# A change to a kernel

A Trainium2 kernel in Tile for eight cores. Each change is traced through the code before it is run; then its result is given, and at the end why.

## The inputs

From the reference program:

~~~python
D_MODEL = 1024
BATCH = 1
SEQ = 256
DEPTH = 2
N_META = 16
N_MIXERS = 2
POOL_WINDOWS = (2, 4, 8, 16)
N_POOL_GROUPS = len(POOL_WINDOWS)
POOL_GROUP = D_MODEL // N_POOL_GROUPS
DIFF_HEAD_DIM = 64
DIFF_HEADS = D_MODEL // (2 * DIFF_HEAD_DIM)
D_FF = 256 * ((8 * D_MODEL // 3 + 255) // 256)
Q_BLOCK = 128
EPS = 1e-6
N_POOL_LAYERS = (DEPTH + 1) // 2
N_ATTN_LAYERS = DEPTH // 2
kernel_name = 'hybrid_pool_diffattn_macaron'
_drawn_inputs = setup_float32
def setup_float32(seed: int = 0) -> dict:
    key = jax.random.key(0)
    ks = jax.random.split(key, 20)
    f32 = jnp.float32
    nrm = lambda k, s, sc: jax.random.normal(k, s, f32) * sc
    gain = lambda k, s: 1.0 + 0.02 * jax.random.normal(k, s, f32)
    NP, NA = N_POOL_LAYERS, N_ATTN_LAYERS
    return {
        'x': jax.random.normal(ks[0], (BATCH, SEQ, D_MODEL), f32),
        'meta_tokens': nrm(ks[1], (N_META, D_MODEL), 1.0),
        'ffn_norm_pre': gain(ks[2], (DEPTH, 2, D_MODEL)),
        'ffn_norm_post': gain(ks[3], (DEPTH, 2, D_MODEL)),
        'ffn_w1': nrm(ks[4], (DEPTH, 2, D_MODEL, D_FF), D_MODEL ** -0.5),
        'ffn_w3': nrm(ks[5], (DEPTH, 2, D_MODEL, D_FF), D_MODEL ** -0.5),
        'ffn_w2': nrm(ks[6], (DEPTH, 2, D_FF, D_MODEL), D_FF ** -0.5),
        'mix_norm_pre': gain(ks[7], (DEPTH, D_MODEL)),
        'mix_norm_post': gain(ks[8], (DEPTH, D_MODEL)),
        'pool_w': nrm(ks[9], (NP, N_POOL_GROUPS, POOL_GROUP, POOL_GROUP), POOL_GROUP ** -0.5),
        'pool_b': nrm(ks[10], (NP, N_POOL_GROUPS, POOL_GROUP), 0.01),
        'pool_scale': 1.0 + 0.1 * jax.random.normal(ks[11], (NP, D_MODEL), f32),
        'attn_w_qkv': nrm(ks[12], (NA, D_MODEL, 3 * D_MODEL), D_MODEL ** -0.5),
        'attn_w_o': nrm(ks[13], (NA, D_MODEL, D_MODEL), D_MODEL ** -0.5),
        'attn_lambda_q1': nrm(ks[14], (NA, DIFF_HEAD_DIM), 0.1),
        'attn_lambda_k1': nrm(ks[15], (NA, DIFF_HEAD_DIM), 0.1),
        'attn_lambda_q2': nrm(ks[16], (NA, DIFF_HEAD_DIM), 0.1),
        'attn_lambda_k2': nrm(ks[17], (NA, DIFF_HEAD_DIM), 0.1),
        'attn_subln': gain(ks[18], (NA, 2 * DIFF_HEAD_DIM)),
    }
def setup_float32(seed=0):
    import zlib
    import numpy as np
    out = dict(_drawn_inputs(seed))
    spreads = {}
    factors = {'ffn_norm_post': 3.119,
     'attn_lambda_q1': 200.0,
     'attn_subln': 200.0,
     'mix_norm_pre': 3.01,
     'mix_norm_post': 3.499}
    for name, (base, spread) in spreads.items():
        noise = np.random.default_rng([zlib.crc32(name.encode()), seed]).standard_normal(out[name].shape)
        drawn = base * np.exp(spread * noise) if base else spread * noise
        out[name] = __import__('jax').numpy.asarray(drawn.astype(out[name].dtype))
    for name, factor in factors.items():
        out[name] = (out[name] * factor).astype(out[name].dtype)
    return out
def setup_inputs():
    return {k: jnp.asarray(v).astype(jnp.bfloat16) for k, v in setup_float32(0).items()}
~~~

## The kernel

This version passes the check below. Parts that the changes do not touch are left out, as marked.

~~~python
import math
import concourse.bass as bass
from concourse import mybir
BF = mybir.dt.bfloat16
FP = mybir.dt.float32
HF = mybir.dt.float16
I32 = mybir.dt.int32
ALU = mybir.AluOpType
ACTF = mybir.ActivationFunctionType
AX = mybir.AxisListType
D = 1024
FF = 352
MT = (128, 128, 96)
EPS = 1e-6
HALO = 15
W_OF = (18, 16)
T0_OF = (0, 144)
LAM_INIT = 0.8 - 0.6 * math.exp(-0.3)
PRE, POST, MPRE, MPOST, PB, PS, SUB = 0, 32, 64, 80, 96, 104, 112
WINS = (2, 4, 8, 16)
OWNPR = 0.25
PRIO = (
    (0.25, 0.25, 0.5, 0.25, 0.5, 0.25, 0.25, 0.25, 2.0, 2.0),
    (1.0, 0.25, 1.0, 0.25, 0.5, 0.0, 0.25, 1.5, 1.0, 1.0),
)
UVPEN = 0.25
def input_shard_spec():
    c8 = ("core_a", "core_b", "hbm")
    return {
        "ffn_w1": (None, None, None, c8),
        "ffn_w3": (None, None, None, c8),
        "ffn_w2": (None, None, c8, None),
        "attn_w_o": (None, c8, None),
    }
def kernel(tc, ins, outs):
# ... lines 36 to 38 left out
    nc.scalar.preload_act_table_set("natural_log_exp_and_others")
    with tc.sbuf_pool(name="cst", bufs=1) as cst, tc.sbuf_pool(
        name="wts", bufs=1
    ) as wts, tc.sbuf_pool(name="xch", bufs=1) as xch, tc.sbuf_pool(
        name="wrk", bufs=2
    ) as wrk, tc.psum_pool(name="ps", bufs=2) as ps, tc.tile_pool(
        name="dr", bufs=1, space=bass.MemoryType.DRAM
    ) as dr:
        x0 = wts.tile([128, D], BF, name="x0")
        x1 = wts.tile([128, D], BF, name="x1")
        xm = wts.tile([16, D], BF, name="xm")
        nc.sync.dma_start(out=x0[:], in_=ins["x"][0, 0:128, :])
        vpre = wts.tile([32, 128], BF, name="vpre")
# ... lines 52 to 55 left out
        def load_ffn(i, j):
            w1 = wts.tile([128, 8, FF], BF, name=f"w1_{i}{j}", tag="w1", bufs=3)
            w3 = wts.tile([128, 8, FF], BF, name=f"w3_{i}{j}", tag="w3", bufs=3)
            w2 = wts.tile([128, 3, D], BF, name=f"w2_{i}{j}", tag="w2", bufs=3)
# ... lines 60 to 62 left out
            for wt, st in ((w1, s1), (w3, s3)):
                kc = 1 if i + j else 2
                for k in range(0, 8, kc):
                    pending.append((wt[:, k : k + kc, :], st[:, k : k + kc, :]))
            for m, ms in enumerate(MT):
                cc_ = 512 if i + j else 1024
                for c in range(0, D, cc_):
                    pending.append((w2[0:ms, m, c : c + cc_], s2[m * 128 : m * 128 + ms, c : c + cc_]))
            W1[i, j], W3[i, j], W2[i, j] = w1, w3, w2
        def pump(after=None, n=1):
            for _ in range(n):
                if not pending:
                    return
                o, i = pending.pop(0)
                d = nc.sync.dma_start(out=o, in_=i)
                if after is not None:
                    tc.add_manual_dep(d.ins, after.ins.name, mybir.DependencyInfo(mybir.DependencyClass.Sync, mybir.DependencyReason.DATA), reason="load pacing")
# ... lines 80 to 82 left out
        pw = wts.tile([128, 8, 256], BF, name="pw")
# ... lines 84 to 87 left out
        wqkv = wts.tile([128, 8, 3, 128], BF, name="wqkv")
# ... lines 89 to 93 left out
        wo = wts.tile([128, D], BF, name="wo")
        pending.append((wo[:], ins["attn_w_o"][0]))
        load_ffn(1, 1)
        o1024 = cst.tile([128, 128], BF, name="o1024")
        nc.vector.memset(o1024[:], 1.0 / 1024)
        ones_f = cst.tile([128, 296], FP, name="ones_f")
        nc.vector.memset(ones_f[:], 1.0)
        idf = cst.tile([128, 128], FP, name="idf")
        nc.gpsimd.affine_select(out=idf[:], in_=ones_f[:, 0:128], pattern=[[-1, 128]], compare_op=ALU.is_equal, fill=0.0, base=0, channel_multiplier=1)
        id_h = cst.tile([128, 128], HF, name="id_h")
        nc.vector.tensor_copy(id_h[:], idf[:])
        id_b = cst.tile([128, 128], BF, name="id_b")
        nc.vector.tensor_copy(id_b[:], idf[:])
        band = cst.tile([128, 296], BF, name="band")
        nc.gpsimd.affine_select(out=band[:], in_=ones_f[:], pattern=[[-1, 296]], compare_op=ALU.is_equal, fill=0.0, base=31, channel_multiplier=1)
        o128 = cst.tile([128, 128], BF, name="o128")
        nc.vector.memset(o128[:], 1.0 / 128)
        zer = cst.tile([128, 64], FP, name="zer")
        nc.vector.memset(zer[:], 0.0)
        tri = cst.tile([128, 64], FP, name="tri")
# ... lines 114 to 116 left out
        tri_b = cst.tile([128, 64], BF, name="tri_b")
        nc.vector.tensor_copy(tri_b[:], tri[:])
        stk = cst.tile([128, 64], FP, name="stk")
        nc.vector.tensor_add(stk[:], idf[:, 0:64], idf[:, 64:128])
        iot = cst.tile([128, 144], FP, name="iot")
        nc.gpsimd.iota(iot[:], pattern=[[1, 144]], base=1, channel_multiplier=0, allow_small_or_imprecise_dtypes=True)
        vec = wts.tile([81, 128], BF, name="vec")
# ... lines 124 to 129 left out
        pbr = wts.tile([128, D], BF, name="pbr")
        nc.gpsimd.memset(pbr[:], 0.0)
        nc.gpsimd.dma_start(out=pbr[0:1, :], in_=ins["pool_b"].rearrange("a g p -> a (g p)"))
        lamv = wts.tile([1, 4, 64], BF, name="lamv")
        for i, nm in enumerate(("q1", "k1", "q2", "k2")):
# ... lines 135 to 137 left out
        SEL = (("am", 0, 0), ("a0", 0, 16), ("b1", 1, 144))
        for nm, g, base in SEL:
            sel[nm] = cst.tile([128, W_OF[g]], BF, name="sel_" + nm)
        cntA = cst.tile([128, 18], FP, name="cntA")
        invA = cst.tile([128, 4, 18], FP, name="invA")
        inv = [cst.tile([128, 8, w], HF, name=f"inv{g}") for g, w in enumerate(W_OF)]
        for i, w in enumerate(WINS):
            nc.gpsimd.memset(inv[1][:, 2 * i : 2 * i + 2, :], 1.0 / w)
        gv = cst.tile([128, 113], FP, name="gv")
        psg = cst.tile([128, 8], FP, name="psg")
        oneb = cst.tile([128, 32], BF, name="oneb")
        nc.vector.memset(oneb[:], 1.0)
        epst = cst.tile([128, 1], FP, name="epst")
        nc.vector.memset(epst[:], EPS)
        def gb(col, w):
            return gv[:, col : col + 8].unsqueeze(2).to_broadcast([128, 8, w])
        sgn = cst.tile([128, 1], FP, name="sgn")
        nc.vector.memset(sgn[0:64, :], 1.0)
        SLOTS = {"UV": 3, "O": 3, "F": 2}
# ... lines 157 to 159 left out
        HOP = {"P": 0.19, "A": 0.14, "D": 0.14}
        def arrival(t, g):
            t = max(t + 0.5, free_t["X"]) + 0.0456 * W_OF[g]
            free_t["X"] = t
            return t + 0.33
        threads = []
        class Thread:
            def __init__(self, gen, prio):
                self.gen, self.prio, self.done, self.value = gen, prio, False, None
                self.req = next(gen)
                threads.append(self)
            def resume(self, v):
                try:
                    self.req = self.gen.send(v)
                except StopIteration as e:
                    self.done, self.value = True, e.value
                    threads.remove(self)
        class Event:
            done, value = False, 0.0
        gains_done = Event()
        def release(tag, t, n=1):
            slots[tag] += n
            slot_t[tag] = max(slot_t[tag], t)
        def keep_warm(t):
            tag = next((x for x in ("F", "O", "UV") if slots[x] and slot_t[x] < t - 0.3), None)
            if tag is None:
                return
            n = int((t - max(free_t["P"], slot_t[tag]) - 0.1) * 0.9 / 0.066)
            if n < 2:
                return
            wm = ps.tile([128, 128], FP, name="wm", tag=tag, bufs=SLOTS[tag])
            for _ in range(min(n, 70)):
                nc.tensor.matmul(wm[:], o1024[:], o1024[:], start=True, stop=True)
        def run():
            while threads:
                best = None
                for th in sorted(threads, key=lambda x: x.prio):
                    r = th.req
                    if r[0] == "join":
                        if r[1].done:
                            best = (th, r[1].value)
                            break
                    elif r[0] == "alloc":
                        if slots[r[1]] >= r[2]:
                            slots[r[1]] -= r[2]
                            best = (th, slot_t[r[1]])
                            break
                if best is None:
                    ops = [th for th in threads if th.req[0] in free_t]
                    assert ops, [(th.req, th.prio) for th in threads]
                    th = min(ops, key=lambda x: max(x.req[2], free_t[x.req[0]]) + 0.3 * x.prio + (x.req[3] if len(x.req) > 3 else 0.0))
                    e, d, dep = th.req[:3]
                    t = max(dep, free_t[e])
                    if e == "P":
                        keep_warm(t)
                    free_t[e] = t + d
                    best = (th, t + d + HOP[e])
                best[0].resume(best[1])
        h = {}
        def own(g, t):
            w = W_OF[g]
            t = yield ("D", 0.17, t)
            for nm, gg, base in SEL:
                if gg == g:
                    nc.vector.tensor_copy(sel[nm][:], band[:, bass.ds(pid * W_OF[g] + (31 + T0_OF[g] - base), w)])
            yield ("alloc", "F", 1)
            t = yield ("P", 0.5, t)
            hp = ps.tile([128, 8, w], FP, name="hp", tag="F", bufs=2)
            srcs = ((xm, sel["am"], 16), (x0, sel["a0"], 128)) if g == 0 else ((x1, sel["b1"], 128),)
            for n, (xt, st, k) in enumerate(srcs):
                for ft in range(8):
                    nc.tensor.matmul(hp[:, ft, :], xt[0:k, ft * 128 : ft * 128 + 128], st[0:k, :], start=(n == 0 and ft == 0), stop=(n == len(srcs) - 1), skip_group_check=True)
            t = yield ("D", 0.22, t)
            ht = xch.tile([128, 8, w], FP, name=f"h0_{g}")
            nc.vector.tensor_copy(ht[:], hp[:])
            release("F", t)
            h[g] = ht
        def gains(t):
            yield ("alloc", "F", 1)
            t = yield ("P", 0.1, t)
            vps = ps.tile([128, 113], BF, name="vps", tag="F", bufs=2)
            nc.tensor.transpose(vps[:, 0:32], vpre[:], id_b[0:32, 0:32])
            t = yield ("D", 0.15, t)
            nc.vector.tensor_copy(gv[:, 0:32], vps[:, 0:32])
            release("F", t)
            gains_done.done, gains_done.value = True, t
        def gains2(t):
            yield ("alloc", "F", 1)
            t = yield ("P", 0.1, t)
            vps = ps.tile([128, 113], BF, name="vps", tag="F", bufs=2)
            nc.tensor.transpose(vps[:, 0:81], vec[:], id_b[0:81, 0:81])
            t = yield ("D", 0.15, t)
            nc.vector.tensor_copy(gv[:, 32:113], vps[:, 0:81])
            release("F", t)
            t = yield ("D", 0.08, t)
            nc.vector.tensor_scalar(gv[:, 32:64], gv[:, 32:64], 0.5, None, ALU.mult)
            nc.vector.tensor_scalar(gv[:, 112:113], gv[:, 112:113], 1.0 - LAM_INIT, None, ALU.mult)
            t = yield ("D", 0.08, t)
            nc.vector.tensor_mul(psg[:], gv[:, PS : PS + 8], gv[:, MPOST : MPOST + 8])
        def counts(t):
            t = yield ("D", 0.5, t)
            nc.vector.tensor_copy(cntA[:], iot[:, bass.ds(pid * 18, 18)])
            for i, w in enumerate(WINS):
                nc.vector.tensor_scalar(invA[:, i, :], cntA[:], float(w), None, ALU.min)
            t = yield ("D", 0.5, t)
            nc.vector.reciprocal(invA[:], invA[:])
            t = yield ("D", 0.2, t)
            nc.vector.tensor_copy(inv[0][:].rearrange("p (i c) w -> p i c w", c=2), invA[:].unsqueeze(2).to_broadcast([128, 4, 2, 18]))
        def lam(t):
            t = yield ("D", 0.2, t)
            lp = cst.tile([1, 2, 64], FP, name="lp")
            nc.vector.tensor_mul(lp[:], lamv[:, 0:3:2, :], lamv[:, 1:4:2, :])
            t = yield ("D", 0.2, t)
            ld = cst.tile([1, 2], FP, name="ld")
            nc.vector.tensor_reduce(ld[:], lp[:], AX.X, ALU.add)
            t = yield ("A", 0.1, t)
            le = cst.tile([1, 2], FP, name="le")
            nc.scalar.activation(le[:], ld[:], ACTF.Exp)
            t = yield ("D", 0.07, t)
            l1 = cst.tile([1, 1], FP, name="l1")
            nc.vector.tensor_sub(l1[:], le[:, 1:2], le[:, 0:1])
            t = yield ("D", 0.07, t)
            nl = cst.tile([1, 1], FP, name="nl")
            nc.vector.tensor_scalar(nl[:], l1[:], -LAM_INIT, None, ALU.add)
            yield ("alloc", "F", 1)
            t = yield ("P", 0.05, t)
            lps = ps.tile([128, 1], FP, name="lps", tag="F", bufs=2)
            nc.tensor.matmul(lps[:], ones_f[0:1, 0:128], nl[:], start=True, stop=True)
            t = yield ("D", 0.07, t)
            nc.vector.tensor_copy(sgn[64:128, :], lps[64:128, :])
            release("F", t)
        hnT = {}
        def first(g, x, t):
            n = 8 * W_OF[g]
            if g not in hnT:
                hnT[g] = xch.tile([128, 8, n], HF, name=f"hn0_{g}")
            o = hnT[g]
            xt, k, off = ((xm, 16, 0), (x0, 128, 16), (x1, 128, 0))[x]
            ss = wrk.tile([128, 1], FP, name="ss", tag=f"ss{x}", bufs=1)
            junk = wrk.tile([128, D], BF, name="junk", tag=f"junk{min(x, 1)}", bufs=1)
            if x == 0:
                t = yield ("D", 1.1, t)
                nc.vector.scalar_tensor_tensor(junk[0:k, :], xt[0:k, :], 1.0, xt[0:k, :], ALU.mult, ALU.mult, accum_out=ss[0:k, :])
            else:
                t = yield ("A", 1.05, t)
                nc.scalar.activation(junk[0:k, :], xt[0:k, :], ACTF.Square, accum_out=ss[0:k, :])
            l = wrk.tile([128, 1], FP, name="rs_l", tag=f"n1l{x}", bufs=1)
            t = yield ("A", 0.19, t)
            nc.scalar.activation(l[0:k, :], ss[0:k, :], ACTF.Ln, bias=epst[0:k, :], scale=1.0 / D)
            t = yield ("A", 0.1, t)
            nc.scalar.activation(l[0:k, :], l[0:k, :], ACTF.Exp, scale=-0.5)
            t = yield ("D", 0.4, t)
            xn = wrk.tile([128, D], HF, name="xn", tag=f"xn{min(x, 1)}", bufs=1)
            nc.vector.tensor_scalar(xn[0:k, :], xt[0:k, :], l[0:k, 0:1], None, ALU.mult)
            if x == 0:
                ta = yield ("alloc", "UV", 1)
                t = yield ("P", 0.25, max(t, ta))
                tp = ps.tile([128, 8, k], HF, name="tp", tag="UV", bufs=3)
                for ft in range(8):
                    nc.tensor.transpose(tp[:, ft, :], xn[0:k, ft * 128 : ft * 128 + 128], id_h[0:k, 0:k])
                tg = yield ("join", gains_done)
# ... lines 321 to 325 left out
            for f0, f1 in ((0, 5), (5, 8)) if x == 1 else ((0, 8),):
                tg_ = "O" if x == 2 else "UV"
                ta = yield ("alloc", tg_, 1)
                tp = ps.tile([128, 8, k], HF, name="tp", tag=tg_, bufs=3)
# ... lines 330 to 347 left out
        def hn_k(g, kt):
            t = hnT[g]
            if len(t.shape) == 3:
                return t[:, kt, :]
            return t[:, :, kt, :]
        NSEM = 24
        cnt = [0]
        bufs = {}
        shared = []
        for st in range(5):
            for g in range(2):
                w = W_OF[g]
                r = xch.tile([128, 8, 8, w], BF, name=f"a2r_{st}{g}")
                bufs["r", st, g] = r
                shared.append(r[:])
        for st in range(4):
            for g in range(2):
                w = W_OF[g]
                bufs["m", st, g] = xch.tile([128, 8, w], HF, name=f"agm_{st}{g}")
                e = xch.tile([128, 8, 8, w], HF, name=f"age_{st}{g}")
                bufs["e", st, g] = e
                shared.append(e[:])
        for g in range(2):
            w = W_OF[g]
            bufs["pm", g] = xch.tile([128, 8, w], HF, name=f"plm_{g}")
            bufs["pe", g] = xch.tile([128, 9, 8, w], HF, name=f"ple_{g}")
            shared.append(bufs["pe", g][:])
        nc.gpsimd.memset(bufs["pe", 0][:, 0, :, :], 0.0)
        for g in range(2):
            pc, nh = 4 * W_OF[g], 2
            bufs["m", 4, g] = xch.tile([pc, nh, 128], BF, name=f"fim_{g}")
            e = xch.tile([pc, 8, nh, 128], BF, name=f"fie_{g}")
            bufs["e", 4, g] = e
            shared.append(e[:])
        with tc.collective(replica_groups=G8, shared_outs=shared, sems=NSEM) as cc:
            sems = list(cc.sems)
            def a2a(st, g):
                s, r = bufs["s", st, g], bufs["r", st, g]
                sem = sems.pop()
                inc = cc.remote_dma_broadcast_einops(
                    r[:].rearrange("p r t w -> p r (t w)"),
                    s[:].rearrange("p r t w -> p r (t w)"),
                    remote_sem=sem,
                    rearrange="R p S f -> S p R f",
                )
                cc.wait_inc(sem, inc, acquire=[r[:]])
            def ag(st, g):
                m, e = bufs["m", st, g], bufs["e", st, g]
                sem = sems.pop()
                pat = "R p f -> S p R f"
                mi = m[:].rearrange("p t w -> p (t w)")
                eo = e[:].rearrange("p r t w -> p r (t w)")
                inc = cc.remote_dma_broadcast_einops(eo, mi, remote_sem=sem, repeat=pat)
                cc.wait_inc(sem, inc, acquire=[e[:]])
            def down(st, g, mts, lhs, rhs, ncol, joins, t):
                w = W_OF[g]
                ta = yield ("alloc", "O", 3)
                chunks = ((0, 3), (3, 3), (6, 2))
                ops = [ps.tile([128, 3, 160], FP, name="op", tag="O", bufs=3) for _ in chunks]
                nm = len(mts)
                for mi, ksz in enumerate(mts):
                    if joins:
                        t = yield ("join", joins[mi])
                    te = []
                    for ci, (op, (f0, nf)) in enumerate(zip(ops, chunks)):
                        te.append((yield ("P", nf * 0.074, max(t, ta))))
                        for f in range(nf):
                            nc.tensor.matmul(
                                op[:, f, 0:ncol],
                                lhs(mi, f0 + f),
                                rhs(mi),
                                start=(mi == 0 and f == 0),
                                stop=(mi == nm - 1),
                                skip_group_check=True,
                            )
                s = wrk.tile([128, 8, 8, w], BF, name="a2s", tag=f"a2s{g}", bufs=1)
                bufs["s", st, g] = s
                tl = 0.0
                for ci, (op, (f0, nf)) in enumerate(zip(ops, chunks)):
                    cp, e = (nc.vector.tensor_copy, "D") if ci == 1 else (nc.scalar.copy, "A")
                    so = s[:, :, f0 : f0 + nf, :].rearrange("p d f j -> p f d j")
                    t = yield (e, 0.07 + (0.145 if e == "D" else 0.115) * nf, te[ci])
                    cp(so, op[:, 0:nf, 0 : 8 * w].rearrange("p f (d j) -> p f d j", d=8))
                    tl = max(tl, t)
                    release("O", t)
                a2a(st, g)
                return arrival(tl, g)
            def silu(ms, m, up, n, g, vev, hid, t):
                t = yield ("D", 0.22, t)
                c = wrk.tile([128, 144], FP, name="sl_c", tag=f"sl_c{g}", bufs=3)[0:ms, 0:n]
                p = wrk.tile([128, 144], FP, name="sl_p", tag=f"sl_p{g}", bufs=3)[0:ms, 0:n]
                nc.vector.tensor_scalar(c, up[0:ms, 0:n], -42.0, None, ALU.max)
                release("UV", t)
                t = yield ("A", 0.21, t)
                nc.scalar.activation(p, c, ACTF.Exp, scale=-1.0)
                t = yield ("A", 0.21, t)
                nc.scalar.activation(p, p, ACTF.Ln, bias=1.0)
                t = yield ("A", 0.21, t)
                nc.scalar.activation(p, p, ACTF.Exp, scale=-1.0)
                t = yield ("D", 0.22, t)
                nc.vector.tensor_mul(c, c, p)
                vp, tv = yield ("join", vev)
                t = yield ("D", 0.22, max(t, tv))
                nc.vector.tensor_mul(hid[0:ms, m, 0:n], c, vp[0:ms, 0:n])
                release("UV", t)
                return t
            def ffn(st, g, i, j, t):
                w1, w3, w2 = W1[i, j], W3[i, j], W2[i, j]
                n = 8 * W_OF[g]
                hid = wrk.tile([128, 3, 144], BF, name="hid", tag=f"hid{g}", bufs=1)
                chains = []
                vevs = []
                for x, wt in enumerate((w1, w3)):
                    for m, ms in enumerate(MT):
                        ta = yield ("alloc", "UV", 1)
                        tm = yield ("P", n * 8 / 1950.0, max(t, ta), UVPEN)
                        pt = ps.tile([128, 144], FP, name="uv", tag="UV", bufs=3)
                        for k in range(8):
                            last = nc.tensor.matmul(pt[0:ms, 0:n], wt[:, k, m * 128 : m * 128 + ms], hn_k(g, k), start=(k == 0), stop=(k == 7))
                            if k % 4 == 3:
                                pump(last)
                        if x == 0:
                            vevs.append(Event())
                            chains.append(Thread(silu(ms, m, pt, n, g, vevs[m], hid, tm), mains[g].prio))
                        else:
                            vevs[m].done, vevs[m].value = True, (pt, tm)
                if st == 0:
                    owns[g] = Thread(own(g, tm), OWNPR)
                    if g == 0:
                        later["gains"] = Thread(gains2(tm), 1)
                        later["counts"] = Thread(counts(tm + 2.0), 1)
                    else:
                        later["lam"] = Thread(lam(tm + 4.0), 2)
                return (
                    yield from down(st, g, MT, lambda mi, ft: w2[0 : MT[mi], mi, ft * 128 : ft * 128 + 128], lambda mi: hid[0 : MT[mi], mi, 0:n], n, chains, 0.0)
                )
            def gather_sum(st, g, ident, t):
                ta = yield ("alloc", "F", 1)
                r = bufs["r", st, g]
                w = W_OF[g]
                t = yield ("P", 0.0041 * 8 * w, max(t, ta))
                F = ps.tile([128, 8, w], FP, name="F", tag="F", bufs=2)
                for s in range(8):
                    nc.tensor.matmul(F[:].rearrange("p t w -> p (t w)"), ident[:], r[:, s, :, :].rearrange("p t w -> p (t w)"), start=(s == 0), stop=(s == 7))
                return F, t
            def ew(w):
                return 0.07 + 8 * w / 960.0
            def square(g, src, w, t):
                t = yield ("A", ew(w), t)
                P = wrk.tile([128, 8, w], BF, name="P", tag=f"P{g}", bufs=1)
                nc.scalar.activation(P[:], src, ACTF.Square)
                return P, t
            def rstd(g, P, w, t):
                ta = yield ("alloc", "F", 1)
                t = yield ("P", 0.2, max(t, ta))
                S = ps.tile([128, w], FP, name="S", tag="F", bufs=2)
                for ft in range(8):
                    nc.tensor.matmul(S[:], o1024[:], P[:, ft, :], start=(ft == 0), stop=(ft == 7))
                l = wrk.tile([128, w], FP, name="rs_l", tag=f"nw{g}l")
                r = wrk.tile([128, w], FP, name="rs_r", tag=f"nw{g}r")
                t = yield ("A", 0.16, t)
                nc.scalar.activation(l[:], S[:], ACTF.Ln, bias=epst[:])
                release("F", t)
                t = yield ("A", 0.11, t)
                nc.scalar.activation(r[:], l[:], ACTF.Exp, scale=-0.5)
                return r[:].unsqueeze(1).to_broadcast([128, 8, w]), t
            def update(g, F, Fg_of, hcur, w, t):
                P, tq = yield from square(g, F, w, t)
                tg = yield ("D", ew(w), t)
                Fg = wrk.tile([128, 8, w], FP, name="Fg", tag=f"Fg{g}", bufs=1)
                nc.vector.tensor_mul(Fg[:], *Fg_of)
                release("F", max(tq, tg))
                r1, t = yield from rstd(g, P, w, tq)
                t = yield ("D", ew(w), max(t, tg))
                nc.vector.tensor_mul(Fg[:], Fg[:], r1)
                t = yield ("D", ew(w), t)
                cnt[0] += 1
                hn_ = xch.tile([128, 8, w], FP, name=f"hnew{cnt[0]}")
                nc.vector.tensor_add(hn_[:], Fg[:], hcur)
                return hn_, t
            def norm(g, o, hcur, gpre, w, t):
                P, tq = yield from square(g, hcur, w, t)
                ta = t + 0.5 + 8 * w / 450.0
                a = wrk.tile([128, 8, w], FP, name="apn", tag=f"apn{g}", bufs=1)
                nc.gpsimd.tensor_mul(a[:], hcur, gb(gpre, w))
                r2, t = yield from rstd(g, P, w, tq)
                t = yield ("D", ew(w), max(t, ta))
                nc.vector.tensor_mul(o, a[:], r2)
                return t
            def send_norm(st, g, gpre, t):
                t = yield from norm(g, bufs["m", st, g][:], h[g][:], gpre, W_OF[g], t)
                ag(st, g)
                hnT[g] = bufs["e", st, g]
                return arrival(t, g)
            pool_a = Event()
            def mid_pool(g, t):
                yield ("join", owns[g])
                yield ("join", later["gains"])
                w = W_OF[g]
                wh = w + HALO
                pm, pe = bufs["pm", g], bufs["pe", g]
                F, t = yield from gather_sum(0, g, id_b, t)
                h1, t = yield from update(g, F[:], (F[:], gb(POST + 0, w)), h[g][:], w, t)
                t = yield from norm(g, pm[:], h1[:], MPRE + 0, w, t)
                sem = sems.pop()
                inc = cc.remote_dma_broadcast_einops(
                    pe[:, 1:9].rearrange("p r t w -> p r (t w)"), pm[:].rearrange("p t w -> p (t w)"), remote_sem=sem, repeat="R p f -> S p R f"
                )
                cc.wait_inc(sem, inc, acquire=[pe[:]])
                tx = arrival(t, g)
                to = yield ("D", 0.15, t)
                hp = wrk.tile([128, 8, wh], HF, name="hp_n", tag=f"hp_n{g}", bufs=1)
                nc.vector.tensor_copy(hp[:, :, HALO:], pm[:])
                tn = yield ("D", 0.12, t)
                nh = wrk.tile([128, 8, w], HF, name="nh", tag=f"nh{g}", bufs=1)
                nc.vector.tensor_scalar(nh[:], pm[:], -1.0, None, ALU.mult)
                ta = yield ("alloc", "F", 1)
                ta = yield ("P", 0.75, max(tn, ta))
                Y = ps.tile([128, 8, w], FP, name="Y", tag="F", bufs=2)
                for x in range(8):
                    nc.tensor.matmul(Y[:, x, :], pbr[:, x * 128 : x * 128 + 128], oneb[:, 0:w], start=(x == 0), stop=False, skip_group_check=True)
                def mix(src, stop):
                    for q in range(4):
                        for dt_ in range(2):
                            for ct in range(2):
                                nc.tensor.matmul(
                                    Y[:, 2 * q + dt_, :], pw[:, 2 * q + ct, dt_ * 128 : dt_ * 128 + 128], src[:, 2 * q + ct, :], start=False, stop=stop and ct == 1, skip_group_check=True
                                )
                mix(nh, False)
                if g:
                    yield ("join", pool_a)
                t = yield ("D", 0.12, tx)
                nc.vector.tensor_copy(hp[:, :, 0:HALO], pe[:, bass.ds(pid, 1), :, w - HALO : w].rearrange("p o t w -> p (o t) w"))
                if g == 0:
                    nc.gpsimd.tensor_copy(bufs["pe", 1][:, 0, :, 1:16], pe[:, 8, :, w - HALO : w])
                    pool_a.done = True
                a2 = wrk.tile([128, 6, wh - 1], HF, name="pa2", tag="pa2", bufs=1)
                a4 = wrk.tile([128, 4, wh - 3], HF, name="pa4", tag="pa4", bufs=1)
                a8 = wrk.tile([128, 2, wh - 7], HF, name="pa8", tag="pa8", bufs=1)
                sm = wrk.tile([128, 8, w], HF, name="psm", tag="psm", bufs=1)
                df = wrk.tile([128, 8, w], HF, name="df", tag="df", bufs=1)
# ... lines 589 to 602 left out
                if g == 0:
                    yield ("join", later["counts"])
                t = yield ("D", 0.15, max(t, t1))
                nc.vector.tensor_mul(df[:], sm[:], inv[g][:])
                t = yield ("P", 0.5, max(t, ta))
                mix(df, True)
                t = yield ("D", ew(w), t)
                m = wrk.tile([128, 8, w], FP, name="pm", tag="pm", bufs=1)
                nc.vector.tensor_mul(m[:], Y[:], gb(PS, w))
                h[g], t = yield from update(g, m[:], (Y[:], psg[:].unsqueeze(2).to_broadcast([128, 8, w])), h1[:], w, t)
                return (yield from send_norm(0, g, PRE + 8, t))
            def mid(st, g, ident, gpost, gpre, t):
                F, t = yield from gather_sum(st, g, ident, t)
                h[g], t = yield from update(g, F[:], (F[:], gb(gpost, W_OF[g])), h[g][:], W_OF[g], t)
                return (yield from send_norm(st, g, gpre, t))
            kT = xch.tile([128, 272], HF, name="kT")
            vA = xch.tile([72, 2, 128], BF, name="vA")
            vB = xch.tile([128, 128], BF, name="vB")
            KT = ((0, 72), (72, 72), (144, 128))
            VT = (vA[:, 0, :], vA[:, 1, :], vB[:])
            qz = xch.tile([128, 4, 128], HF, name="qz")
            nc.gpsimd.memset(qz[:], 0.0)
            def attn(g, t):
                st = 3
                w = W_OF[g]
                n = 8 * w
                t0 = T0_OF[g]
                q0 = 16 if g == 0 else 0
                vts = wrk.tile([128, 144], BF, name="vts", tag="vts")
                tx = []
                def project(x):
                    ta = yield ("alloc", "UV", 1)
                    tm = yield ("P", 0.59, max(t, ta))
                    pt = ps.tile([128, 144], FP, name="qkv", tag="UV", bufs=3)
                    for k in range(8):
                        last = nc.tensor.matmul(pt[:, 0:n], wqkv[:, k, x, :], hn_k(g, k), start=(k == 0), stop=(k == 7))
                        if k % 4 == 3:
                            pump(last, 2)
                    if x == 0:
                        for a in (0, 64):
                            te = yield ("A", 0.2, tm)
                            nc.scalar.activation(
                                qz[a : a + 64, 2 * g : 2 * g + 2, a : a + 64],
                                pt[a : a + 64, q0 : q0 + 128].rearrange("p (z q) -> p z q", z=2),
                                ACTF.Copy,
                                scale=0.125,
                            )
                    else:
                        te = yield ("D", 0.22, tm)
                        nc.vector.tensor_copy(kT[:, t0 : t0 + n] if x == 1 else vts[:, 0:n], pt[:, 0:n])
                    release("UV", te)
                    tx.append(te)
                for x in range(2):
                    yield from project(x)
                kvd[g].done = True
                yield ("join", kvd[0])
                yield ("join", later["lam"])
                def soft(qt, S, t):
                    a0 = t0 + q0 + qt * 64
                    nk = a0 + 64
                    t = yield ("D", 0.07 + nk / 960.0, t)
                    nm = wrk.tile([128, 1], FP, name="nm", tag=f"nm{g}")
                    nc.vector.tensor_reduce(nm[:], S[:, 0:nk], AX.X, ALU.max, negate=True)
                    t = yield ("A", 0.2 + nk / 1400.0, t)
                    E = wrk.tile([128, 272], BF, name="E", tag=f"E{g}")
                    sm = wrk.tile([128, 1], FP, name="sm", tag=f"sm{g}")
                    nc.scalar.activation(E[:, 0:nk], S[:, 0:nk], ACTF.Exp, bias=nm[:], accum_out=sm[:])
                    release("UV", t)
                    t = yield ("D", 0.07, t)
                    rc = wrk.tile([128, 1], FP, name="rc", tag=f"rc{g}")
                    nc.vector.reciprocal(rc[:], sm[:])
                    t = yield ("D", 0.22, t)
                    Dg = wrk.tile([128, 64], BF, name="Dg", tag=f"Dg{g}")
# ... lines 676 to 678 left out
                    aT = ps.tile([128, 3, 64], FP, name="aT", tag="O", bufs=3)
# ... lines 680 to 682 left out
                    aS = wrk.tile([128, 3, 64], BF, name="aS", tag=f"aS{g}")
# ... lines 684 to 688 left out
                    e, cp = ("A", nc.scalar.copy) if qt else ("D", nc.vector.tensor_copy)
# ... lines 690 to 695 left out
                for qt in range(2):
# ... lines 697 to 699 left out
                    S = ps.tile([128, 272], FP, name="Sc", tag="UV", bufs=3)
# ... lines 701 to 706 left out
                vp = ps.tile([128, 2, 128], BF, name="vp", tag="O", bufs=3)
# ... lines 708 to 725 left out
                oT = ps.tile([128, 128], FP, name="oT", tag="F", bufs=2)
# ... lines 727 to 730 left out
                sqo = wrk.tile([128, 128], BF, name="sqo", tag=f"sqo{g}", bufs=1)
                nc.scalar.activation(sqo[:], oT[:], ACTF.Square)
                to = yield ("D", 0.26, t)
                og = wrk.tile([128, 128], FP, name="og", tag=f"og{g}", bufs=1)
# ... lines 735 to 738 left out
                So = ps.tile([128, 128], FP, name="So", tag="F", bufs=2)
                nc.tensor.matmul(So[:], o128[:], sqo[:], start=True, stop=True)
                l = wrk.tile([128, 128], FP, name="ro_l", tag=f"ro_l{g}", bufs=1)
# ... lines 742 to 747 left out
                oN = wrk.tile([128, 144], BF, name="oN", tag=f"oN{g}", bufs=1)
# ... lines 749 to 756 left out
            def final(g, t):
# ... lines 758 to 761 left out
                hb = wrk.tile([128, 2, w, 4], BF, name="hb", tag="hb")
# ... lines 763 to 767 left out
                tp = ps.tile([128, 2, 128], BF, name="ftp", tag="UV", bufs=3)
# ... lines 769 to 803 left out
            def main(g, xs, prio):
                ths = [Thread(first(g, x, tx), prio + 0.2 * (x == 0)) for x, tx in xs]
                t = 0.0
                for th in ths:
                    t = max(t, (yield ("join", th)))
                yield from group(g, t)
            ET = mybir.EngineType
# ... lines 811 to 818 left out
~~~

## The check

Each version is built for the chip and then run in the instruction-level simulator with its race detector on. The run must end, and the outputs must be finite and agree with the reference within bounds. A version can fail by a data race, a semaphore race, a deadlock, NaN or inf, wrong values, a read of memory that it has not written, or a refusal by the build. The simulator fills memory that was never written with NaN and refuses most reads of bytes that still belong to an earlier tile. Tile gives a tile its slot at its first write; tiles of one tag take their slots in the order in which the code first writes them, while other ready work may be reordered; a deadlock over slots is found when the kernel is built.

## Change 1, to the kernel above

~~~diff
--- before.py
+++ after.py
@@ -234,6 +234,7 @@
             nc.vector.tensor_copy(ht[:], hp[:])
             release("F", t)
             h[g] = ht
+            return t
         def gains(t):
             yield ("alloc", "F", 1)
             t = yield ("P", 0.1, t)
@@ -256,6 +257,7 @@
             nc.vector.tensor_scalar(gv[:, 112:113], gv[:, 112:113], 1.0 - LAM_INIT, None, ALU.mult)
             t = yield ("D", 0.08, t)
             nc.vector.tensor_mul(psg[:], gv[:, PS : PS + 8], gv[:, MPOST : MPOST + 8])
+            return t
         def counts(t):
             t = yield ("D", 0.5, t)
             nc.vector.tensor_copy(cntA[:], iot[:, bass.ds(pid * 18, 18)])
@@ -476,7 +478,8 @@
                     if g == 0:
                         later["gains"] = Thread(gains2(tm), 1)
                         later["counts"] = Thread(counts(tm + 2.0), 1)
-                    else:
+                    preps[g] = Thread(prep0(g), 1)
+                    if g:
                         later["lam"] = Thread(lam(tm + 4.0), 2)
                 return (
                     yield from down(st, g, MT, lambda mi, ft: w2[0 : MT[mi], mi, ft * 128 : ft * 128 + 128], lambda mi: hid[0 : MT[mi], mi, 0:n], n, chains, 0.0)
@@ -492,9 +495,9 @@
                 return F, t
             def ew(w):
                 return 0.07 + 8 * w / 960.0
-            def square(g, src, w, t):
+            def square(g, src, w, t, nm="P"):
                 t = yield ("A", ew(w), t)
-                P = wrk.tile([128, 8, w], BF, name="P", tag=f"P{g}", bufs=1)
+                P = wrk.tile([128, 8, w], BF, name=nm, tag=f"{nm}{g}", bufs=1)
                 nc.scalar.activation(P[:], src, ACTF.Square)
                 return P, t
             def rstd(g, P, w, t):
@@ -525,21 +528,88 @@
                 hn_ = xch.tile([128, 8, w], FP, name=f"hnew{cnt[0]}")
                 nc.vector.tensor_add(hn_[:], Fg[:], hcur)
                 return hn_, t
-            def norm(g, o, hcur, gpre, w, t):
-                P, tq = yield from square(g, hcur, w, t)
-                ta = t + 0.5 + 8 * w / 450.0
-                a = wrk.tile([128, 8, w], FP, name="apn", tag=f"apn{g}", bufs=1)
-                nc.gpsimd.tensor_mul(a[:], hcur, gb(gpre, w))
-                r2, t = yield from rstd(g, P, w, tq)
-                t = yield ("D", ew(w), max(t, ta))
-                nc.vector.tensor_mul(o, a[:], r2)
-                return t
-            def send_norm(st, g, gpre, t):
-                t = yield from norm(g, bufs["m", st, g][:], h[g][:], gpre, W_OF[g], t)
-                ag(st, g)
-                hnT[g] = bufs["e", st, g]
-                return arrival(t, g)
+            def prep(g, hcur, gpre, w, t):
+                hg = wrk.tile([128, 8, w], FP, name="hg", tag=f"hg{g}")
+                nc.gpsimd.tensor_mul(hg[:], hcur, gb(gpre, w))
+                t = yield ("A", ew(w), t)
+                hq = wrk.tile([128, 8, w], BF, name="hq", tag=f"hq{g}")
+                nc.scalar.activation(hq[:], hcur, ACTF.Square)
+                return hq, hg, t
+            def upnorm(g, F, Fg_of, hcur, pr, gpre, o, send, w, t):
+                hq, hg, th = yield ("join", pr)
+                tg = yield ("D", ew(w), t)
+                Fg = wrk.tile([128, 8, w], FP, name="Fg", tag=f"Fg{g}", bufs=2)
+                nc.vector.tensor_mul(Fg[:], *Fg_of)
+                P, tq = yield from square(g, F, w, t)
+                release("F", max(tq, tg))
+                Fgg = wrk.tile([128, 8, w], FP, name="Fgg", tag=f"Fgg{g}", bufs=1)
+                nc.gpsimd.tensor_mul(Fgg[:], Fg[:], gb(gpre, w))
+                tgg = tg + 0.35 + 8 * w / 450.0
+                ta = yield ("alloc", "F", 1)
+                t = yield ("P", 0.3, max(tq, ta, th))
+                S = ps.tile([128, 4, w], FP, name="S", tag="F", bufs=2)
+                def stat(x, src, first=False):
+                    for ft in range(8):
+                        nc.tensor.matmul(S[:, x, :], o1024[:], src[:, ft, :], start=(first and ft == 0), stop=(ft == 7), skip_group_check=True)
+                stat(0, P, True)
+                stat(3, hq)
+                tp3 = yield ("D", ew(w), tg)
+                P3 = wrk.tile([128, 8, w], BF, name="P3", tag=f"P3{g}", bufs=1)
+                nc.vector.scalar_tensor_tensor(P3[:], Fg[:], 2.0, hcur, ALU.mult, ALU.mult)
+                P2, tp2 = yield from square(g, Fg[:], w, tg, "P2")
+                ts = yield ("P", 0.25, max(tp2, tp3))
+                stat(2, P3)
+                stat(1, P2)
+                l = wrk.tile([128, w], FP, name="rs_l", tag=f"nw{g}l")
+                t = yield ("A", 0.16, t)
+                nc.scalar.activation(l[:], S[:, 0, :], ACTF.Ln, bias=epst[:])
+                R = RR[g]
+                tr = yield ("A", 0.11, t)
+                nc.scalar.activation(R[:, 1, :], l[:], ACTF.Exp, scale=-0.5)
+                t = yield ("A", 0.11, t)
+                nc.scalar.activation(R[:, 0, :], l[:], ACTF.Exp, scale=-1.0)
+                t = yield ("D", 0.13, max(t, ts))
+                y = wrk.tile([128, 3, w], FP, name="y", tag=f"y{g}", bufs=1)
+                nc.vector.tensor_mul(y[:], S[:, 1:4, :], R[:])
+                release("F", t)
+                r1 = R[:, 1:2, :].to_broadcast([128, 8, w])
+                tu = yield ("D", ew(w), max(tr, tgg))
+                nc.vector.tensor_mul(Fgg[:], Fgg[:], r1)
+                t = yield ("D", 0.13, t)
+                q = wrk.tile([128, w], FP, name="q", tag=f"q{g}", bufs=1)
+                nc.vector.tensor_reduce(q[:], y[:].rearrange("p k w -> p w k"), AX.X, ALU.add)
+                t = yield ("D", 0.08, t)
+                nc.vector.tensor_scalar(q[:], q[:], 0.0, None, ALU.max)
+                tu = yield ("D", ew(w), tu)
+                nc.vector.tensor_add(Fgg[:], Fgg[:], hg[:])
+                t = yield ("A", 0.11, t)
+                nc.scalar.activation(l[:], q[:], ACTF.Ln, bias=epst[:])
+                r2 = wrk.tile([128, w], FP, name="rs_r", tag=f"nw{g}r")
+                t = yield ("A", 0.11, t)
+                nc.scalar.activation(r2[:], l[:], ACTF.Exp, scale=-0.5)
+                t = yield ("D", ew(w), max(t, tu))
+                nc.vector.tensor_mul(o, Fgg[:], r2[:].unsqueeze(1).to_broadcast([128, 8, w]))
+                send()
+                cnt[0] += 1
+                hn_ = xch.tile([128, 8, w], FP, name=f"hnew{cnt[0]}")
+                nc.gpsimd.tensor_mul(hn_[:], Fg[:], r1)
+                nc.gpsimd.tensor_add(hn_[:], hn_[:], hcur)
+                return hn_, t
+            def sender(st, g):
+                def f():
+                    ag(*(st, g))
+                    hnT[g] = bufs["e", st, g]
+                return f
             pool_a = Event()
+            preps = {}
+            RR = {}
+            for g_, w_ in enumerate(W_OF):
+                RR[g_] = cst.tile([128, 3, w_], FP, name=f"RR{g_}")
+                nc.gpsimd.memset(RR[g_][:, 2, :], 1.0)
+            def prep0(g):
+                t = yield ("join", owns[g])
+                t = max(t, (yield ("join", later["gains"])))
+                return (yield from prep(g, h[g][:], MPRE + 0, W_OF[g], t + 0.3))
             def mid_pool(g, t):
                 yield ("join", owns[g])
                 yield ("join", later["gains"])
@@ -547,13 +617,14 @@
                 wh = w + HALO
                 pm, pe = bufs["pm", g], bufs["pe", g]
                 F, t = yield from gather_sum(0, g, id_b, t)
-                h1, t = yield from update(g, F[:], (F[:], gb(POST + 0, w)), h[g][:], w, t)
-                t = yield from norm(g, pm[:], h1[:], MPRE + 0, w, t)
-                sem = sems.pop()
-                inc = cc.remote_dma_broadcast_einops(
-                    pe[:, 1:9].rearrange("p r t w -> p r (t w)"), pm[:].rearrange("p t w -> p (t w)"), remote_sem=sem, repeat="R p f -> S p R f"
-                )
-                cc.wait_inc(sem, inc, acquire=[pe[:]])
+                def send():
+                    sem = sems.pop()
+                    inc = cc.remote_dma_broadcast_einops(
+                        pe[:, 1:9].rearrange("p r t w -> p r (t w)"), pm[:].rearrange("p t w -> p (t w)"), remote_sem=sem, repeat="R p f -> S p R f"
+                    )
+                    cc.wait_inc(sem, inc, acquire=[pe[:]])
+                h1, t = yield from upnorm(g, F[:], (F[:], gb(POST + 0, w)), h[g][:], preps[g], MPRE + 0, pm[:], send, w, t)
+                preps[g] = Thread(prep(g, h1[:], PRE + 8, w, t + 1.6), 1.0)
                 tx = arrival(t, g)
                 to = yield ("D", 0.15, t)
                 hp = wrk.tile([128, 8, wh], HF, name="hp_n", tag=f"hp_n{g}", bufs=1)
@@ -609,12 +680,16 @@
                 t = yield ("D", ew(w), t)
                 m = wrk.tile([128, 8, w], FP, name="pm", tag="pm", bufs=1)
                 nc.vector.tensor_mul(m[:], Y[:], gb(PS, w))
-                h[g], t = yield from update(g, m[:], (Y[:], psg[:].unsqueeze(2).to_broadcast([128, 8, w])), h1[:], w, t)
-                return (yield from send_norm(0, g, PRE + 8, t))
+                h[g], t = yield from upnorm(g, m[:], (Y[:], psg[:].unsqueeze(2).to_broadcast([128, 8, w])), h1[:], preps[g], PRE + 8, bufs["m", 0, g][:], sender(0, g), w, t)
+                preps[g] = Thread(prep(g, h[g][:], PRE + 16, w, t + 1.6), 1.0)
+                return arrival(t, g)
             def mid(st, g, ident, gpost, gpre, t):
                 F, t = yield from gather_sum(st, g, ident, t)
-                h[g], t = yield from update(g, F[:], (F[:], gb(gpost, W_OF[g])), h[g][:], W_OF[g], t)
-                return (yield from send_norm(st, g, gpre, t))
+                w = W_OF[g]
+                h[g], t = yield from upnorm(g, F[:], (F[:], gb(gpost, w)), h[g][:], preps[g], gpre, bufs["m", st, g][:], sender(st, g), w, t)
+                if st < 3:
+                    preps[g] = Thread(prep(g, h[g][:], (0, MPRE + 8, PRE + 24)[st], w, t + 1.6), 1.0)
+                return arrival(t, g)
             kT = xch.tile([128, 272], HF, name="kT")
             vA = xch.tile([72, 2, 128], BF, name="vA")
             vB = xch.tile([128, 128], BF, name="vB")
~~~

### Trace

1. The hunks, in order.
- `own` and `gains2`: each gains `return t`. No memory is touched.
- `ffn`: at `st == 0` each g creates `preps[g] = Thread(prep0(g), 1)`; `lam` stays for g=1.
- `square`: takes a name, giving tags `P{g}` and `P2{g}`.
- `norm` and `send_norm` go; `prep`, `upnorm` and `sender` come. Among the tags touched: `hg`, `hq`, `Fg` (bufs=2), `Fgg`, `P`, `P2`, `P3`, `y`, `q`, `nw{g}l`, `nw{g}r`, and PSUM tag `F` for `S` [128,4,w].
- `preps`, `RR` (cst, [128,3,w]) and `prep0` are added.
- `mid_pool`: the pool broadcast moves into `send`; both updates become `upnorm`.
- `mid`: uses `upnorm` and starts the next `prep`.

2. The returns. `prep0` does `t = yield ("join", owns[g])`, then `max(t, (yield ("join", later["gains"])))`. A join delivers `r[1].value`, which is `e.value` of StopIteration, so both returns are needed, and both are present. `owns[g]` is assigned before the new Thread. `later["gains"]` is looked up only after the first join resumes, the same lookup `mid_pool` makes. `prep` returns `hq, hg, t`, `prep0` forwards it by `yield from`, and `hq, hg, th = yield ("join", pr)` unpacks three.

3. Algebra. With `Fg` = F·gpost and r1 = (mean F² + eps)^-0.5, the new h is Fg·r1 + hcur. Its mean square is r1²·mean(Fg²) + r1·mean(2·Fg·hcur) + mean(hcur²). Columns of `S`: 0 is P, 1 is P2, 2 is P3 with the factor 2.0, 3 is hq. R[:,0] is exp(-l) = r1², R[:,1] is exp(-0.5 l) = r1, R[:,2] is the memset 1.0. `y = S[:, 1:4] * R` therefore pairs each term with its factor, and the reduction over k gives q. `o = (Fg·gpre·r1 + hcur·gpre)·r2` equals the old output. Could q go negative by rounding? The `max` with 0.0 and the `epst` bias keep Ln finite. Squares in bf16 were already averaged before; the new cross product is signed, and its rounding averages over 1024 features.

4. Is each `prep` gain the one its `upnorm` uses? prep0: MPRE+0, first use MPRE+0. After h1: PRE+8, second use PRE+8. After the pool: PRE+16, for the first `mid` (st=1). The tuple at st=1 gives MPRE+8 for st=2; at st=2 it gives PRE+24 for st=3; st=3 starts none. That sequence fits the layout (PRE by 8 per FFN, MPRE by 8 per layer). The arguments in `group` are left out.

5. `S` in PSUM. The size is 4·18·4 = 288 bytes, one bank. Only `stat(0, P, True)` at ft=0 has start. Does the missing start on columns 3, 2 and 1 add stale data? The Trainium skill's PSUM page says a starting matmul clears the bits of the whole bank over its quadrants, and a later non-starting write overwrites where the bit is clear. Trip ft=0 of `stat(3, hq)` thus overwrites, and ft=1 to 7 add. The columns are disjoint, and no second start enters this tile. Matmuls complete in program order, and every `stat` is emitted before the Ln that reads `S[:, 0, :]`, so the bank's dependency tracking puts PE before ACT. The later `y` read on DVE is in the same tile and is tracked likewise.

6. Counted slots of `F`, two in all. `gather_sum` takes one; `upnorm` joins `pr` while holding it. Can that join need an F? `prep0` needs `own` and `gains2`, which do, but `mid_pool` joins both before `gather_sum`. Later preps request only A. F is released after both `Fg` and `P` have been emitted; only then is S allocated, and S is released after `y`, with the Ln before it. In the pool Y is held, then `m` and `Fg` read it, then it is released. Each g holds at most one slot. Group 1 parked on `pool_a` with Y leaves the other slot, which `lam` can hold only briefly. `keep_warm` takes a tag only if the counter is positive, so its tile does not exceed the two.

7. Slots of SBUF tags. `m` with tag `pm`, bufs=1, is shared by both groups. Group 1 may emit its `m` before group 0 has emitted `square` of its own, since `upnorm` yields first. Is that a cycle? Group 0's square needs its `m` and slot `P0`; P0's previous tile was read by an earlier `stat`. That work is likely ready and can run, so the slot likely frees. `Fgg`, `P2`, `P3`, `y` and `q` are per group, used by strictly sequential upnorms. `hg` and `hq` have two slots, and the next prep starts after the old readers are emitted.

8. `Fg` now has bufs=2 in `upnorm` and bufs=1 in the surviving `update`, with the same tag. `final`, partly left out, may still call `update`. Whether mixed counts on one tag are accepted cannot be read from the printed lines; if one count wins, even one slot works, because `Fg` readers in an upnorm end with the gpsimd `hn_` product, before the next first write in code.

9. Operands. GpSimd reads `hcur`, `gv`, `Fg`, `R` and `hn_`, all in SBUF; no PSUM operand reaches it. `y` has one PSUM input, and `nc.vector.tensor_mul(Fg[:], *Fg_of)` has one. `P3` uses two SBUF inputs, both starting at partition 0, so they share a quadrant. `R[:, 1:2, :].to_broadcast` is a size-1 dim with step 0. `RR` row 2 is memset while the code is set up, rows 1 and 0 by ACT before `y`. The second write of `l` follows both Exp reads, and R's rewrite one stage later follows the gpsimd read of r1 in code; the dependency tracking covers both.

10. Exchange. `send()` follows the write of `o`, so the source is complete in dependency order; `sems.pop()` still happens once per send, so the count against 24 is unchanged. `sender` sets `hnT[g]` before `upnorm` returns, hence before the next FFN. The sum `hn_` is produced on gpsimd after the send. If a wait delays it, can it block the arrival? No send of the same stage depends on it, only later stages do. The gpsimd copy into `bufs["pe", 1][:, 0]` touches block 0, while the broadcast lands in blocks 1 to 8.

11. Growth in bytes per partition: hg 2176, hq 1088, Fg 1088, Fgg 1088, P2 and P3 1088, y and RR 816, q 136, less apn 1088: about 6.4 KB. The large items (weights about 52 KB for the FFNs, receive buffers about 52 KB) leave about half of the 208 KiB for the rest, a margin that is likely enough.

12. Weighing. No certain fault was met. The remaining doubts are the mixed `bufs` on `Fg` and a possible unseen use of `norm` or `send_norm`. The riskiest new access is the accumulation of four sums in one bank of `S`, closed by `start=(first and ft == 0)` with only `stat(0, P, True)` issued first. The forecast is that the version passes.

Verdict before the run: it passes the check (chance of passing: 79 in 100).

### Result

The version was refused by the build.

~~~text
AssertionError: In a pool, same tags must have the same bufs, align_bytes and offset, but bufs 1 != 2 or align_bytes 32 != 32 or offset None != None for Fg0
~~~

## Trying a fix

Step 8 found this fault. The message's `Fg0` is `tag=f"Fg{g}"` for g=0: its 1 is the `bufs=1` in `update`, its 2 the `bufs=2` in `upnorm`. While the two share the tag, a repair needs one count; raising `update` keeps the change's double buffer, for both groups.

~~~diff
--- before.py
+++ after.py
@@ -518,5 +518,5 @@
                 P, tq = yield from square(g, F, w, t)
                 tg = yield ("D", ew(w), t)
-                Fg = wrk.tile([128, 8, w], FP, name="Fg", tag=f"Fg{g}", bufs=1)
+                Fg = wrk.tile([128, 8, w], FP, name="Fg", tag=f"Fg{g}", bufs=2)
                 nc.vector.tensor_mul(Fg[:], *Fg_of)
                 release("F", max(tq, tg))
~~~

Both printed tiles of tag `Fg{g}` now ask for two slots, so the assertion has nothing to compare unequal. The extra slot was already counted in the change and adds no space beyond it. Other printed shared tags, such as `nw{g}l`, `nw{g}r`, `F`, `UV` and `O`, agree. The risk left is a fault that the refusal hid: a left-out line calling `norm`, or the numbers of the four sums in `S`. Neither looks likely. Chance of passing: 86 in 100.

The patched version passed the check.

The run confirms that one `bufs` value at both creators of the tag lets the version build and pass; the patched version was not run on a chip. The patch cures the fault, adds no order and gives up no part of the change. Setting `bufs=1` in `upnorm` would also make the counts equal, but it would drop the change's second slot, and no run tested it. That no left-out line calls `norm` was a guess the pass bears out for the lines the build reaches.

## Why change 1 failed

In one pool, tiles of one tag share one set of slots, so the builder asserts that every creator of the tag that the build reaches gives the same `bufs`, `align_bytes` and `offset`. The rule comes from the message; here only `bufs` differed. Before the change, the printed lines had a single creator of this tag, in `update`, so no second count was seen there. The later caller of `update` is not printed; the likely one is `final`, partly left out.

On a chip. The build refuses this version, so no program exists and nothing reaches a chip.

The trace in hindsight. Step 8 found the exact pair of lines and then let it go: "Whether mixed counts on one tag are accepted cannot be read from the printed lines; if one count wins, even one slot works". It followed only the case in which the builder settles on one of the two counts, and step 12 carried the point only as a remaining doubt. A tag names one set of slots, so two counts for it contradict each other, and that disagreement deserved the main weight. `update` had also lost every printed caller while the change left it standing, which pointed to a use elsewhere.

Step 12 called the four sums in `S` the riskiest new access; the patched version keeps them and passes. The margin in step 11 was not at issue.

To carry over. When a change adds a place that creates a tile under an existing tag of a pool, or edits one, compare `bufs`, `align_bytes` and `offset` at every creator of that tag in that pool, including older functions that are still called: the builder refuses values that differ.
